# A change to a kernel

A Trainium2 kernel in raw Bass. Each change is traced through the code before it is run; then its result is given, and at the end why.

## The inputs

From the reference program:

~~~python
D_MODEL = 1024
BATCH = 1
SEQ = 256
DEPTH = 2
GRID_W = 64
CTX_LEN = 256
D_MIX = 1024
HEAD_DIM = 64
EPS = 1e-6
A_GROUPS = 4
A_WIDTH = A_GROUPS * HEAD_DIM
CHUNK = 128
B_HEADS = 8
B_KV_HEADS = 2
B_GROUP = B_HEADS // B_KV_HEADS
B_WIDTH = B_HEADS * HEAD_DIM
B_KV_WIDTH = B_KV_HEADS * HEAD_DIM
Q_BLOCK = 128
ATTN_SCALE = HEAD_DIM ** -0.5
ROPE_THETA = 10000.0
HALF_ROT = HEAD_DIM // 2
ROPE_FREQS = HALF_ROT // 2
C_HEADS = 4
C_WIDTH = C_HEADS * HEAD_DIM
M_CHUNK = 128
F_BIAS_LO = 3.0
F_BIAS_HI = 6.0
SPLIT_SIZES = (A_WIDTH, A_WIDTH, A_WIDTH,
               B_WIDTH, B_KV_WIDTH, B_KV_WIDTH, B_WIDTH,
               C_WIDTH, C_WIDTH, C_WIDTH, C_WIDTH, C_WIDTH, 4 * C_HEADS)
D_IN = 3 * A_WIDTH + 2 * B_WIDTH + 2 * B_KV_WIDTH + 5 * C_WIDTH + 4 * C_HEADS
N_MIXERS = 2
N_A_LAYERS = (DEPTH + 1) // 2
N_B_LAYERS = DEPTH // 2
ATTN_SCALE_2 = HEAD_DIM ** -0.5
A_DILATED = ((128, 1), (512, 4), (2048, 16))
A_N_GROUPS = 3
B_HEADS_2 = D_MODEL // HEAD_DIM
def setup_inputs(seed=0):
    out = dict(first_inputs(seed))
    for name, value in second_inputs(seed + 1).items():
        if name != "x":
            out[name + "_2"] = value
    return out
def setup_inputs(seed=0):
    import zlib
    import numpy as np
    out = dict(_drawn_inputs(seed))
    spreads = {}
    factors = {'b_ada': 4.506,
     'g_norm': 5.502,
     'b_s': 8.0,
     'g_q': 8.0,
     'g_k': 8.0,
     'g_head': 8.0,
     'norm_mix_2': 8.0,
     'norm_ffn_2': 4.813,
     'rel_bias_2': 4.696,
     'a_q_norm_2': 8.0,
     'a_k_norm_2': 8.0,
     'b_f_bias_2': 8.0,
     'b_q_norm_2': 8.0,
     'b_k_norm_2': 8.0,
     'router_group_b_2': 7.751,
     'router_expert_b_2': 8.0}
    for name, (base, spread) in spreads.items():
        noise = np.random.default_rng([zlib.crc32(name.encode()), seed]).standard_normal(out[name].shape)
        drawn = base * np.exp(spread * noise) if base else spread * noise
        out[name] = __import__('jax').numpy.asarray(drawn.astype(out[name].dtype))
    for name, factor in factors.items():
        out[name] = (out[name] * factor).astype(out[name].dtype)
    return out
~~~

## The kernel

This version passes the check below. Parts that the changes do not touch are left out, as marked.

~~~python
from contextlib import ExitStack
import numpy as np
import concourse.bass as bass
from concourse import mybir
F32 = mybir.dt.float32
F32R = mybir.dt.float32r
ALU = mybir.AluOpType
ACT = mybir.ActivationFunctionType
AX = mybir.AxisListType
D = 1024
KB = D // 128
T = 4
LAT = (2, 3)
# ... lines 14 to 19 left out
D_IN = 3344
AU, AV, AZ, BQ, BK, BV, BZ, CQ, CK, CV, CO, CZ, CG = 0, 256, 512, 768, 1280, 1408, 1536, 2048, 2304, 2560, 2816, 3072, 3328
RING = 6
SLOT = 2048
GELU = 0.7978845608028654
N_EXP = 16
CONV = 3
FF = 256
PLACES = ((0,), (0, 1), (1,), (1,))
EXPERTS = [(s, e) for e in range(4) for s in (1, 0, 2, 3)]
MOE_UNITS = [(x, t) for x, (s, _) in enumerate(EXPERTS) for t in PLACES[s]]
MOE_ITEMS = [(0, 0), (0, 1)] + [it for x in range(1, N_EXP) for it in ((x, 0), (x, 1), (x - 1, 2))] + [(N_EXP - 1, 2)]
R_HOT, R_G16, R_LOGITS = 72, 192, 256
CHUNKS = [(3072, 3344), (1024, 1536), (512, 1024), (0, 512), (2048, 2560), (2560, 3072), (1536, 2048)]
CTX_LAST = [(3328, 3344), (1280, 1536), None, None, (2304, 2560), (2560, 2816), None]
# ... lines 35 to 38 left out
NK = 1230
# ... lines 40 to 51 stand in the diff
    return [(a, b, ([f for x, y, f in EVICT_BY if x <= a and b <= y] + [ACT.Copy])[0]) for a, b in zip(cuts, cuts[1:])]
def max_steps(group):
    t0, blocks, _ = group
    return [(t, a) for t in range(2) for a in range(2)] if blocks == 4 else [(None, a) for a in range(2)]
def ring_items():
    items = []
    def chunk(kind, layer, lo, hi):
        for half in range(2):
            items.append((kind, layer, lo, hi, half))
# ... lines 61 to 63 left out
    for n in range(len(CHUNKS)):
# ... lines 65 to 68 left out
        if n + 1 < len(CHUNKS):
            items.append(("win", 0, *CHUNKS[n + 1], 1))
    for c in MODS_DURING[0]:
# ... lines 72 to 77 stand in the diff
            chunk(kind, layer, c * 512, c * 512 + 512)
    for c in MODS_DURING[1]:
# ... lines 80 to 82 left out
    for half in range(2):
        for g in range(3):
# ... lines 85 to 93 stand in the diff
    items.append(("moe", 0))
# ... lines 95 to 100 stand in the diff
    items.append(("moe", 1))
    return items
def build(nc, A, out):
    es = ExitStack()
    with es:
        def sb(name, cols, rows=128):
# ... lines 107 to 113 left out
        XT = sb("XT", KB * 512).rearrange("p (k n) -> p k n", k=KB)
        p_at = nc.sbuf_base
        Pf = sb("P", T * D_IN)
        P = Pf.rearrange("p (t d) -> p t d", t=T)
        q_at = nc.sbuf_base
# ... lines 119 to 123 left out
        acc_at = nc.sbuf_base
        acc = sb("acc", 4 * 512).rearrange("p (a s n) -> p a s n", a=2, s=2)
        def split(name, cols, at):
# ... lines 127 to 133 stand in the diff
        GR = GRf.rearrange("p (s d) -> p s d", s=2)
# ... lines 135 to 141 left out
        M1 = sb("M1", 96).rearrange("p (l s j) -> p l s j", l=2, s=2)
        M2 = sb("M2", 96).rearrange("p (l j) -> p l j", l=2)
        A1 = sb("A1", 32).rearrange("p (l s j) -> p l s j", l=2, s=2)
# ... lines 145 to 158 left out
        pt_at = nc.sbuf_base
# ... lines 160 to 171 stand in the diff
        YP = split("YP", 2 * KB * 256, xt_at).rearrange("p (s k n) -> p s k n", s=2, k=KB)
        PH = split("PH", 12288, p_at)
        OH = split("OH", 2048, x_at)
        ps = es.enter_context(nc.psum_tensor("ps", [128, 4096], F32))[:, :]
        hankel = nc.dram_tensor("hankel", [2, 3, 48, HANKEL], F32).ap()
        def bank(b, lo=0, hi=512):
            return ps[:, b * 512 + lo:b * 512 + hi]
# ... lines 179 to 205 left out
        def S(name):
            if name not in sem:
                sem[name] = es.enter_context(nc.semaphore(name))
            return sem[name]
# ... lines 210 to 213 left out
        for name in ("const_in", "rows_in", "rows_late", "x_in", "oh_in", "chain_dve", "chain_act", "pe_freed", "dve_freed",
                     "vec_T", "vec_cols", "silu_e", "silu_done", "ada_sums", "ada_cols", "mods_done",
                     "sq_sum", "xs", "xs_T", "xt_act", "xt_dve", "proj", "evict", "a2d", "d2a", "p2d", "d2p",
                     "p2a", "a2p", "row_scores", "row_max", "row_sum", "row_log", "max_rows", "max_T", "shift_rows", "scores", "probs",
# ... lines 218 to 224 stand in the diff
        class Count:
            def __init__(self):
                self.n = {}
            def up(self, name, k=1):
                self.n[name] = self.n.get(name, 0) + k
                return self.n[name]
# ... lines 231 to 233 left out
        for it in items:
            flat += [it + item for item in MOE_ITEMS] if it[0] == "moe" else [it]
        index = {}
        for n, it in enumerate(flat):
            index[it] = n
        def slot(n):
            return ring[:, (n % RING) * SLOT:(n % RING + 1) * SLOT]
        def item_ready(eng, n):
            eng.wait_ge(full[n % RING], 16 * fills[n])
        fills, per_slot = [], [0] * RING
        for n, it in enumerate(flat):
            per_slot[n % RING] += 2 if it[0] == "moe" and it[3] < 2 else 1
            fills.append(per_slot[n % RING])
        def dma_item(sp, n):
# ... lines 248 to 252 left out
            else:
                kind, layer, lo, hi, half = it
                w = A[{"ada": "w_ada", "ada2": "w_ada_2", "win": "w_in", "wout": "w_out", "awin": "a_w_in_2",
                       "awout": "a_w_out_2", "bwin": "b_w_in_2", "bwout": "b_w_out_2"}[kind]]
                src = w[layer, half * 512:half * 512 + 512, lo:hi].rearrange("(k p) n -> p k n", p=128)
# ... lines 258 to 264 stand in the diff
                ada_items += 1
# ... lines 266 to 271 left out
            first = len(it) < 5 or it[4] == 0
# ... lines 273 to 281 stand in the diff
                    units_at[n] = units
# ... lines 283 to 323 left out
        def wout_block(q):
# ... lines 325 to 331 stand in the diff
            if 2 <= kb < 6:
# ... lines 333 to 450 left out
        def block_weights(kind, l, chunks, k, n):
            lo = chunks[n][1]
            it = index[(kind, l, lo, lo + 512, k // 4)]
# ... lines 454 to 466 stand in the diff
        SHIFT1 = [split(f"SHIFT1_{n}", 512, p_at + 4 * (2 * n * D_IN + AV)) for n in range(2)]
# ... lines 468 to 478 left out
        def dilated_chunks(half):
            out_ = []
            for g in range(3):
                lo = g * 3072 + half * 512
                out_ += [("q", lo, DQT[:, 4 * g:4 * g + 4, :]), ("k", lo + 1024, DKT[:, 4 * g:4 * g + 4, :]),
                         ("v", lo + 2048, DV[:, :, g])]
            return out_
        def forget_chunks():
            return [(kind, 1024 * a + 512 * h, (FQT[:, 4 * h:4 * h + 4, :], FKT[:, 4 * h:4 * h + 4, :],
                                                 FV[:, :, h, 64:1088].rearrange("p t (h n) -> p t h n", h=8)[:, :, :, 0:64])[a])
                    for a, kind in enumerate("qkv") for h in range(2)]
# ... lines 490 to 712 left out
        def dve_block2(dve, c, invert_rstd, link, to, tt, ts, from_act, from_pe, ada_ops, ada_cols, pending, mods, norm, row_max, split_max, columns_of, out_proj, v):
# ... lines 714 to 730 left out
            def qkv(item_kind, chunks, first, mod=None, beside={}):
# ... lines 732 to 736 left out
                for n in range(len(chunks) + 1):
                    if before in ("q", "k"):
                        for t in range(2):
                            dve.wait_ge(S("evict"), c.up("evict"))
# ... lines 741 to 747 left out
                    if n == len(chunks):
# ... lines 749 to 755 stand in the diff
# ... lines 756 to 765 left out
                    if mod and n % 3 == 2:
                        for _ in ops:
# ... lines 768 to 774 stand in the diff
# ... lines 775 to 783 left out
            def moe(i):
# ... lines 785 to 901 left out
# ... lines 902 to 909 stand in the diff
                    tt(YG[:, place, cols], bank(4 + 2 * place + n), GR[:, 0, cols], ALU.mult).then_inc(S("yg"), 1)
                for x, (s, e) in enumerate(EXPERTS):
                    us = [(t, 2 * (x % 2) + t, unit_moe(i, x, t)) for t in PLACES[s]]
# ... lines 913 to 959 left out
            def finals(p, b):
                dve.wait_ge(S("pv"), c.at("pv"))
# ... lines 962 to 969 stand in the diff
                    tt(lo, w, hi.bitcast(F32), ALU.subtract).then_inc(S("wo_lo_dve"), 1)
                def pair_low(p):
                    o, hi, lo = pair_hi_lo(p)
                    dve.wait_ge(S("o_hi"), p + 1)
                    tt(lo, o, hi.bitcast(F32), ALU.subtract).then_inc(S("o_lo"), 1)
# ... lines 975 to 1011 left out
                for _ in ops:
# ... lines 1013 to 1020 stand in the diff
# ... lines 1021 to 1055 left out
                out_of(7)
# ... lines 1057 to 1063 stand in the diff
            moe(0)
            norm(LAT, lambda s: A2[:, 1, 0, :], lambda s: M2[:, 1, 0:8], dst=XR)
            entrance("bwin", forget_chunks(), 18, 2)
            dve.wait_ge(S("evict"), c.up("evict", 2))
# ... lines 1068 to 1074 left out
            def sums_of_log_sigmoid():
                dve.wait_ge(S("cums"), 1)
                link(v.tensor_copy(CUM, bank(6, 384, 416).rearrange("p (t h) -> p t h", t=2)))
                link(v.memset(NCUM.bitcast(F32), 0.0))
# ... lines 1079 to 1085 stand in the diff
        def pe_block2(pe, c, mm, tp, keep_warm, ada, norm_by_tile, unit, project, from_dve, head, max_rows_transposed, row_bank, gate_rows, out_proj, gate_sets):
# ... lines 1087 to 1091 left out
            def qkv(item_kind, chunks, first, x, mod=False, beside={}):
# ... lines 1093 to 1097 left out
                for n in range(len(chunks)):
                    us = [c.up("proj") - 1 for _ in range(2)]
                    pe.wait_ge(S("evict"), us[1] - 3)
                    for k in range(8):
# ... lines 1102 to 1106 left out
                        for t in range(2):
                            ins = passes(bank(us[t] % 4), lambda s: tokens[n][t][:, s, k],
                                         lambda s: b[:, s], k == 0, k == 7)
                            if k == 7:
                                ins.then_inc(S("proj"), 1)
                        if k < 7:
                            ins.then_inc(S("b_used"), 1)
                        if k == 2 and n in beside:
                            beside[n]()
                        if k == 5 and before in ("q", "k"):
                            pe.wait_ge(S("o_used"), c.at("o_used"))
                            from_dve()
                            pe.wait_ge(S("a2p"), c.at("a2p"))
                            for t in range(2):
                                for a in range(4):
                                    ins = tp(bank(4 + t, 128 * a, 128 * a + 128),
# ... lines 1123 to 1130 stand in the diff
            def out_part(kind, g_col, pairs_ready):
                us = [(c.up("outp") - 1, t, n) for t in LAT for n in range(2)]
# ... lines 1133 to 1518 left out
                           for z in (ST, VWf[:, 0:260], VWf[:, 260:520])]
# ... lines 1520 to 1525 stand in the diff
# ... lines 1526 to 1531 left out
            pool.dma_start(hankel.rearrange("a g c j -> c (a g) j"),
                           Qf[0:48, 0:6 * HANKEL].rearrange("c (g j) -> c g j", g=6)).then_inc(S("hk_out"), 16)
            pool.wait_ge(S("hk_out"), 16)
            chained = 1
            def high(q):
# ... lines 1537 to 1540 left out
                if q >= 4:
                    name, value = win_block_used(q - 4)
                    pool.wait_ge(S(name), value)
# ... lines 1544 to 1546 left out
            for q in range(56):
                if q < 55:
                    high(q + 1)
# ... lines 1550 to 1556 stand in the diff
                        at = 16 * d + 4 * j
# ... lines 1558 to 1564 stand in the diff
                            item_ready(pool, it)
                        if q >= 4:
                            name, value = wout_block_used(q - 4)
                            pool.wait_ge(S(name), value)
# ... lines 1569 to 1571 left out
                        nc.gpsimd.tensor_tensor(lo, w, hi.bitcast(F32), ALU.subtract).then_inc(S("wout_lo"), 1)
            pool_block2(pool)
        @block.scalar
        def _(act):
# ... lines 1576 to 1608 left out
            def first_rows():
                for t in range(T):
                    act.wait_ge(S(f"x_in_{t}"), 16)
                    link(s_.activation(XS[:, t, :], X[:, t, :], ACT.Square, accum_out=ss[:, t:t + 1]))
                s_.activation(rstd, ss, ACT.Sqrt, scale=1.0 / D, bias=eps).then_inc(S("a2d"), 1)
                from_dve()
                for t in range(T):
                    s_.activation(XS[:, t, :], X[:, t, :], ACT.Identity, scale=rstd[:, t:t + 1]
                                  ).then_inc(S("xs"), 1)
            def normalized_rows(tiles):
                roots_ready()
                for t in tiles:
                    act.wait_ge(S("x_tile"), c.up("x_tile"))
                    link(s_.activation(XS[:, t, :], X[:, t, :], ACT.Square, accum_out=ss[:, t:t + 1]))
                    s_.activation(rstd[:, t:t + 1], ss[:, t:t + 1], ACT.Sqrt, scale=1.0 / D, bias=eps
                                  ).then_inc(S("a2d"), 1)
                    from_dve()
                    s_.activation(XS[:, t, :], X[:, t, :], ACT.Identity, scale=rstd[:, t:t + 1]
                                  ).then_inc(S("xs"), 1)
# ... lines 1628 to 1642 left out
            def norm(tiles, scale, shift, mods=0, dst=None):
                normalized_rows(tiles)
                if mods:
                    act.wait_ge(S("mods_done"), mods)
                transposed_rows(tiles, scale, shift, dst)
# ... lines 1648 to 1650 left out
            def transposed_block(k, tiles, scale, shift, dst=None):
                act.wait_ge(S("xs_T"), c.up("xs_T", 2) - 1)
                for s in ((0, 1) if len(tiles) == 4 else (0,)):
                    lo, hi = (256, 512) if s == 0 else (0, 256)
# ... lines 1655 to 1669 stand in the diff
                    if k + 2 < KB:
                        transposed_block(k + 2, range(T), scale, shift)
                    high(k)
                    high(k + 1)
            def evict(dst, src):
                u = c.up("evict") - 1
                act.wait_ge(S("proj"), u + 1)
                s_.activation(dst, src(bank(u % 4)), ACT.Copy).then_inc(S("evict"), 1)
            def from_dve():
                act.wait_ge(S("d2a"), c.up("d2a"))
            def tanh(dst, src, scale=0.5):
                s_.activation(dst, src, ACT.Tanh, scale=scale).then_inc(S("a2d"), 1)
# ... lines 1682 to 1684 left out
            def post(l, ci, L):
                if ci == 0:
                    from_dve()
                    link(s_.activation(BB[:, 0:32], BB[:, 0:32], ACT.Exp, scale=-1.0))
                    s_.activation(BB[:, 0:32], BB[:, 0:32], ACT.Ln, bias=ones[:, 0:1]).then_inc(S("a2d"), 1)
                elif ci == 2:
                    rstd_small(hr, hs, HD)
                elif ci == 4:
                    rstd_small(lnv, lnv, HD)
# ... lines 1694 to 1710 left out
            def attention_block1(l, logs):
# ... lines 1712 to 1724 left out
                for u in range(units):
# ... lines 1726 to 1731 left out
# ... lines 1732 to 1757 stand in the diff
# ... lines 1758 to 1762 left out
                act.wait_ge(S("evict"), c.at("evict"))
                attention_block1(l, [(q, h) for q in range(8) if q % 4 >= 2 or l == 0 for h in range(4)])
                for n in range(len(mlstm_units(l))):
                    act.wait_ge(S("z_T"), 8 * l + n + 1)
                    if n >= 2:
                        act.wait_ge(S("num"), 8 * l + n - 1)
                    s_.activation(E[:, n % 2, 0:512], bank(4 + n % 2), ACT.Copy).then_inc(S("z_T_sb"), 1)
# ... lines 1770 to 1794 left out
        def _(dve):
# ... lines 1796 to 1848 left out
            def ada(kind, l, ch):
                for _ in ada_ops(kind, l, ch):
                    pass
                ada_cols()
                a = c.up("ada") - 1
                pending.append((kind, l, ch, a, bank(6 + a % 2, 0, 8)))
            def ada_cols():
                if pending:
                    kind, l, ch, a, b = pending.pop()
                    dve.wait_ge(S("ada_cols"), a + 1)
                    src = b.rearrange("p (s j) -> p s j", s=2)
                    if kind == "ada":
                        link(tt(M1[:, l, :, 4 * ch:4 * ch + 4], src,
                                rows(VB[:, l * 24 + 4 * ch:l * 24 + 4 * ch + 4], 2), ALU.add))
                    else:
                        link(tt(M2[:, l, 4 * ch:4 * ch + 4], src[:, 0, :],
                                VD[:, l * 48 + 4 * ch:l * 48 + 4 * ch + 4], ALU.add))
# ... lines 1866 to 1894 left out
            def norm(tiles, scale, shift, dst=None):
                for k in range(1, KB, 2):
                    transposed_block(k, tiles, scale, shift, dst)
            def transposed_block(k, tiles, scale, shift, dst=None):
                dve.wait_ge(S("xs_T"), c.up("xs_T", 2))
                for s in ((0, 1) if len(tiles) == 4 else (0,)):
                    lo, hi = (256, 512) if s == 0 else (0, 256)
# ... lines 1902 to 1910 stand in the diff
                low(0)
                low(1)
                for k in (2, 4, 6):
                    if k + 2 < KB:
                        transposed_block(k + 3, range(T), scale, shift)
                    low(k)
                    low(k + 1)
# ... lines 1918 to 1981 left out
            def post(l, ci, L):
                if ci == 0:
                    gates(l)
                elif ci == 2:
                    qk_norm(l)
                elif ci == 4:
                    layer_norm_v(L)
                elif ci == 5:
                    link(ts(P[:, :, CK:CV], P[:, :, CK:CV], 0.125))
                    for t in range(T):
                        link(v.tensor_copy(VX[:, t, :, 0:64], P[:, t, CV:CO].rearrange("p (h d) -> p h d", h=4)))
                        link(v.memset(VX[:, t, :, 64:65], 1.0))
# ... lines 1994 to 2008 left out
            def columns_of(kind, l, ch, b):
                pending.append((kind, l, ch, c.up("ada") - 1, b))
                ada_cols()
            def attention_block1(l, gate_exponents):
                groups, chunks, steps = GROUPS[l], MODS_DURING[l], row_steps(l)
                ops = (op for ch in chunks for op in ada_ops("ada2", 0, ch))
# ... lines 2015 to 2034 left out
                    to("o_used", v.tensor_copy(P[:, t0:t0 + 2, BQ + 256 * kv:BQ + 256 * kv + 256],
                                               bank(4).rearrange("p (t n) -> p t n", t=2)))
# ... lines 2037 to 2099 left out
            def block1(l):
                def sums_and_gated_values(L):
# ... lines 2102 to 2118 left out
                    from_pe()
# ... lines 2120 to 2129 stand in the diff
                    units = 4 if (l == 0 or CTX_LAST[k]) else 2
# ... lines 2131 to 2136 left out
                    dve.wait_ge(S("evict"), c.up("evict", units))
# ... lines 2138 to 2221 left out
                to("d2p", tt(y, y, x3, ALU.mult))
# ... lines 2223 to 2228 stand in the diff
                return ps[:, 1024 * (n % 2):1024 * (n % 2) + 1024].rearrange("p (r c) -> p r c", r=2)[:, :, 0:2 * width] \
# ... lines 2230 to 2312 left out
        def _(pe):
# ... lines 2314 to 2327 left out
            def ada(sides, to=None):
                a, n = c.up("ada") - 1, c.up("ada_dve")
                pe.wait_ge(S("dve_freed"), 2 * n)
                to = bank(6 + a % 2, 0, 8) if to is None else to
                for s in range(sides):
                    for j in range(4):
                        ins = mm(to[:, 4 * s + j:4 * s + j + 1], acc[:, n % 2, n // 2 % 2, 128 * j:128 * j + 128],
                                 ones[:, 0:1], start=True, stop=True)
                ins.then_inc(S("ada_cols"), 1)
# ... lines 2337 to 2357 left out
            def norm(tiles, blocks=range(KB)):
                for k in blocks:
                    for t in tiles:
                        if k == 0:
                            pe.wait_ge(S("xs"), c.up("xs"))
                        ins = tp(bank(k, 128 * t, 128 * t + 128), XS[:, t, 128 * k:128 * k + 128])
                    ins.then_inc(S("xs_T"), 1)
                if k == KB - 1:
                    c.up("xt_act", 4)
# ... lines 2367 to 2373 stand in the diff
                    for k in blocks:
# ... lines 2375 to 2389 left out
                transposes(tiles[-1], range(KB))
# ... lines 2391 to 2398 stand in the diff
                    pe.wait_ge(S("evict"), u - 3)
                fill(bank(u % 4)).then_inc(S("proj"), 1)
            def project(b, t, its, lo, hi, width, kk=4, lhs=lambda kb, t: XT[:, kb, 128 * t:128 * t + 128], blocks=range(KB)):
                for half, n in enumerate(its):
                    item_ready(pe, n)
                    w = slot(n)[:, 0:kk * width].rearrange("p (k n) -> p k n", k=kk)
                    for k in range(kk):
                        if half * kk + k not in blocks:
                            continue
# ... lines 2408 to 2435 stand in the diff
                return slice(64 * i, 64 * i + 64)
# ... lines 2437 to 2631 left out
            def block1(l):
                L = list(range(T)) if l == 0 else list(LAT)
                n = len(L)
                pe.wait_ge(S("mods_done"), l + 1)
# ... lines 2636 to 2642 stand in the diff
# ... lines 2643 to 2655 left out
                def largest():
                    from_dve()
# ... lines 2658 to 2680 stand in the diff
                        from_dve()
# ... lines 2682 to 2767 left out
        for half, at in ((0, s // 64), (1, s % 64)):
# ... lines 2769 to 2813 left out
~~~

## The check

Each version is built for the chip and then run in the instruction-level simulator with its race detector on. The run must end, and the outputs must be finite and agree with the reference within bounds. A version can fail by a data race, a semaphore race, a deadlock, NaN or inf, wrong values, a read of memory that it has not written, or a refusal by the build. The simulator fills memory that was never written with NaN and refuses most reads of bytes that still belong to an earlier tile. The race detector takes semaphore waits and drains, with what follows from them, as order. Queue order serves between TensorE's matmuls and transposes, except in the row-tile case below; on another engine it does not order a compute instruction's write after an earlier compute instruction's read, whatever the distance. It also counts as data races, when nothing orders them, two engines on one PSUM bank and 32-partition quadrant, reads included; two matmuls from different row tiles of one tiling mode into one bank and quadrant; and two Pool instructions in which different Q7 cores both read or both write the same 16 partitions, the cores being counted from each operand's start partition. A wait on an engine's compute instruction covers its earlier compute instructions. Most reads of SBUF or PSUM bytes last written under another tensor's name are refused, padding included.

## Change 1, to the kernel above

~~~diff
--- before.py
+++ after.py
@@ -40,12 +40,16 @@
 HANKEL = 384
 DILATION = ((128, 1), (512, 4), (2048, 16))
 MODS_BEHIND = ({0: (('ada', 0, 4), ('ada', 0, 5)), 1: (('ada', 1, 0),), 2: (('ada', 1, 1), ('ada', 1, 2)), 3: (('ada', 1, 3),), 4: (('ada', 1, 4), ('ada', 1, 5))},
-               {0: (('ada2', 0, 3),), 1: (('ada2', 0, 4),), 2: (('ada2', 0, 5),), 3: (('ada2', 0, 6),), 4: (('ada2', 0, 7),), 5: (('ada2', 0, 8),), 6: (('ada2', 0, 9),)})
-MODS_DURING = ((0, 1, 2), (10, 11))
+               {1: (('ada2', 0, 4),), 2: (('ada2', 0, 5),), 4: (('ada2', 0, 6),), 5: (('ada2', 0, 7),)})
+MODS_DURING = ((0, 1, 2), (8, 9))
+MODS_OUT = ((3,), ())
+MODS_DILATED = ((((0, 10), (0, 11), (1, 0)), ((1, 1), (1, 6), (1, 7))), (((1, 2), (1, 3), (1, 4)), ((1, 5), (1, 8), (1, 9))))
+MODS_FORGET = ((1, 10), (1, 11))
 GROUPS = ([(2, 4, 0), (2, 4, 1), (0, 2, 0), (0, 2, 1)], [(2, 4, 0), (2, 4, 1)])
 UNITS_BLOCK1 = 20
 OUTPUTS_BLOCK1 = 6
 SIDE_CHUNK = (6, 5)
+SIDE_BLOCKS = ((1, 3, 5), (4, 5, 6))
 EVICT_BY = ((0, 512, ACT.Gelu_apprx_tanh), (512, 768, ACT.Silu), (1536, 2048, ACT.Silu), (2816, 3072, ACT.Sigmoid), (3072, 3328, ACT.Silu))
 def evict_parts(lo, hi):
     cuts = sorted({lo, hi} | {x for a, b, _ in EVICT_BY for x in (a, b) if lo < x < hi})
@@ -72,6 +76,8 @@
         chunk("ada2", 0, c * 512, c * 512 + 512)
     for n in range(2):
         chunk("wout", 0, n * 512, n * 512 + 512)
+    for c in MODS_OUT[0]:
+        chunk("ada2", 0, c * 512, c * 512 + 512)
     for n, (lo, hi) in enumerate(CHUNKS):
         chunk("win", 1, lo, hi)
         for kind, layer, c in MODS_BEHIND[1].get(n, ()):
@@ -85,9 +91,10 @@
             for part in range(3):
                 lo = g * 3072 + part * 1024 + half * 512
                 chunk("awin", 0, lo, lo + 512)
-            chunk("ada2", 1, (6 * half + g) * 512, (6 * half + g) * 512 + 512)
-        for c in range(6 * half + 3, 6 * half + 6):
-            chunk("ada2", 1, c * 512, c * 512 + 512)
+            l, c = MODS_DILATED[half][0][g]
+            chunk("ada2", l, c * 512, c * 512 + 512)
+        for l, c in MODS_DILATED[half][1]:
+            chunk("ada2", l, c * 512, c * 512 + 512)
     for half in range(2):
         for n in range(2):
             items.append(("awout", 0, n * 512, n * 512 + 512, half))
@@ -95,6 +102,9 @@
     items.append(("bwf", 0))
     for c in range(6):
         chunk("bwin", 0, c * 512, c * 512 + 512)
+        if c % 3 == 2:
+            l, m = MODS_FORGET[c // 3]
+            chunk("ada2", l, m * 512, m * 512 + 512)
     for half in range(2):
         for n in range(2):
             items.append(("bwout", 0, n * 512, n * 512 + 512, half))
@@ -127,7 +137,7 @@
             return nc.alloc_sbuf_tensor_at(name, [128, cols], F32R, offset=at)[:, :]
         WP = split("WP", CONV * 2 * SLOT, p_at).rearrange("p (c s n) -> p c s n", c=CONV, s=2)
         XP = split("XP", 2 * KB * 256, q_at).rearrange("p (s k n) -> p s k n", s=2, k=KB)
-        OWH = split("OWH", 2048, acc_at).rearrange("p (c n) -> p c n", c=4)
+        OWH = [split(f"OWH_{n}", 512, p_at + 4 * (t * D_IN + at)) for n, (t, at) in enumerate(((2, AV), (3, AV), (2, CK), (3, CK)))]
         HP = split("HP", 2 * 1024, acc_at).rearrange("p (s n) -> p s n", s=2)
         gr_at = nc.sbuf_base
         GRf = sb("GR", 2 * D)
@@ -160,12 +170,15 @@
         PTf = sb("PT", 2 * 768)
         PT = PTf.rearrange("p (a n) -> p a n", a=2)
         VX = sb("VX", 16 * 65).rearrange("p (t h n) -> p t h n", t=4, h=4)
+        vw_at = nc.sbuf_base
         VWf = sb("VW", 8 * 65)
         VW = VWf.rearrange("p (d h n) -> p d h n", d=2, h=4)
         ST = sb("ST", 4 * 65)
         WB = [split(f"WB_{i}", 2048, at).rearrange("p (c s n) -> p c s n", c=2, s=2)
               for i, at in enumerate((gr_at, pt_at + 4 * 1024))]
         WH = split("WH", 4 * 512, gr_at).rearrange("p (c n) -> p c n", c=4)
+        WH1 = [split(f"WH1_{i}", 512, at) for i, at in
+               enumerate((q_at + 4 * 4096, q_at + 4 * 4608, pt_at + 4 * 1024, vw_at))]
         WL = split("WL", RING * SLOT, ring_at).rearrange("p (c n) -> p c n", c=RING)
         XH = split("XH", KB * 512, q_at).rearrange("p (k n) -> p k n", k=KB)
         XL = split("XL", KB * 512, xt_at).rearrange("p (k n) -> p k n", k=KB)
@@ -218,7 +231,7 @@
                      "pv", "o_used", "xs_hi", "xs_lo", "w0_hi", "w0_lo", "rounded", "wout_lo", "wout_used", "y_gated", "yq_hi", "yo_lo", "gate_rows", "gate_rows_sb", "yT", "yT_act", "yT_dve", "outp", "out_first", "wo_hi", "wo_lo", "wo_lo_dve", "o_hi", "o_lo", "hk_ps", "hk_sb", "hk_out", "hk_in",
                      "moe_gu", "moe_exp", "moe_hid", "moe_T", "moe_hT", "w_hi", "w_lo", "w_used", "h_lo", "x_hi", "x_lo",
                      "out_done", "chain_pool", "gf_in", "rel_in", "moe_dve", "vec_in", "ada_used", "ada_rows_sb", "ada_sums_done", "ada_cols0", "x_in_0", "x_in_1", "x_in_2", "x_in_3",
-                     "zm_exp", "b_hi", "b_lo", "b_used", "y_hi", "y_lo", "gains", "xt_hi", "xt_lo", "win_lo", "win_used",
+                     "win_hi", "zm_exp", "b_hi", "b_lo", "b_used", "y_hi", "y_lo", "gains", "xt_hi", "xt_lo", "win_lo", "win_used",
                      "groups", "perm_T", "perm_T_sb", "px", "px_act", "px_dve", "lf_abs", "lf_ln", "lf", "cums", "cums_sb", "x_tile", "gained", "moe_y", "yg", "y_rows", "logits_T", "logits_sb",
                      "args_exp", "vw", "kv", "states", "qk", "z", "z_T", "z_T_sb", "from_state", "inter", "num", "num_used"):
             S(name)
@@ -258,7 +271,7 @@
                 dst = slot(n)[:, 0:4 * (hi - lo)].rearrange("p (k n) -> p k n", k=4)
             sp.dma_start(dst, src).then_inc(s, 16)
         released, units, outs, dve_items, ada_items, mixed = [], 0, 0, 0, 0, 0
-        units_at = {}
+        units_at, win_units = {}, [[], []]
         for n, it in enumerate(flat):
             kind = it[0]
             if kind == "ada":
@@ -273,9 +286,9 @@
             if kind == "win":
                 if first:
                     units += T if it[1] == 0 or CTX_LAST[CHUNKS.index(it[2:4])] else 2
-                    if it[1] == 0:
-                        released.append(("win_used", 7 * CHUNKS.index(it[2:4]) + 4))
-                        continue
+                    win_units[it[1]].append(units)
+                    released.append(("win_used", 7 * (7 * it[1] + CHUNKS.index(it[2:4])) + 4))
+                    continue
             elif kind in ("awin", "bwin"):
                 if first:
                     units += 2
@@ -325,7 +338,7 @@
             n, k = q // 8, q % 8
             it = index[("wout", 0, n * 512, n * 512 + 512, k // 4)]
             cols = slice(512 * (k % 4), 512 * (k % 4) + 512)
-            return it, slot(it)[:, cols], OWH[:, q % 4], WL[:, it % RING, cols]
+            return it, slot(it)[:, cols], OWH[q % 4], WL[:, it % RING, cols]
         def wout_block_used(q):
             return ("outp", T) if q == 7 else ("wout_used", q + (q < 7))
         def y_parts(kb):
@@ -454,13 +467,14 @@
             return slot(it)[:, 512 * (k % 4):512 * (k % 4) + 512], it
         rounded = split("rounded", 400, p_at + 4 * 12672)
         def win_block(q):
-            lo, hi = CHUNKS[q // 8]
-            w, k = hi - lo, q % 8
-            it = index[("win", 0, lo, hi, k // 4)]
+            l, n, k = q // 56, q // 8 % 7, q % 8
+            lo, hi = CHUNKS[n]
+            w = hi - lo
+            it = index[("win", l, lo, hi, k // 4)]
             cols = slice((k % 4) * w, (k % 4) * w + w)
-            return it, slot(it)[:, cols], WH[:, q % 4, 0:w], WL[:, it % RING, cols]
+            return it, slot(it)[:, cols], (WH1[q % 4] if l else WH[:, q % 4])[:, 0:w], WL[:, it % RING, cols]
         def win_block_used(q):
-            return ("win_used", 7 * (q // 8) + q % 8 + 1) if q % 8 < 7 else ("proj", T * (q // 8 + 1))
+            return ("win_used", 7 * (q // 8) + q % 8 + 1) if q % 8 < 7 else ("proj", win_units[q // 56][q // 8 % 7])
         jrev = rounded[:, 0:128]
         ident_r, causal, both = rounded[:, 0:128], [rounded[:, 128:256], rounded[:, 256:384]], rounded[:, 384:400]
         PB = [Ef[:, 0:1024], PTf[:, 0:1024]]
@@ -749,7 +763,9 @@
                         assert before == "v"
                         break
                     if mod and n % 3 == 2:
-                        ops = ada_ops("ada2", 1, mod[n // 3])
+                        if item_kind == "bwin":
+                            ada_cols()
+                        ops = ada_ops("ada2", *mod[n // 3])
                     low(n, 4)
                     low(n, 5)
                     if before in ("q", "k"):
@@ -768,7 +784,8 @@
                             pass
                         ada_cols()
                         a = c.up("ada") - 1
-                        pending.append(("ada2", 1, mod[n // 3], a, bank(6 + a % 2, 0, 8) if n < 8 else bank(5, 0, 8)))
+                        pending.append(("ada2", *mod[n // 3], a, bank(7, 8 * (n // 3), 8 * (n // 3) + 8) if item_kind == "bwin"
+                                        else bank(6 + a % 2, 0, 8) if n < 8 else bank(5, 0, 8)))
                     before = chunks[n][0]
             def first_max(mx, hot, x, w):
                 link(v.reduce_max(mx, x, AX.X))
@@ -902,8 +919,8 @@
                 link(ts(GT, bank(7, 0, 32), 0.5))
                 low(2)
                 if i == 0:
-                    for n in range(3):
-                        columns_of("ada2", 1, 9 + n, bank(6, 256 + 8 * n, 264 + 8 * n))
+                    for n, (l, ch) in enumerate(MODS_DILATED[1][1]):
+                        columns_of("ada2", l, ch, bank(6, 256 + 8 * n, 264 + 8 * n))
                     mods("ada2", 1)
                 def gated(place, n):
                     cols = slice(512 * n, 512 * n + 512)
@@ -962,8 +979,8 @@
                 link(v.reciprocal(RINV2, b[:, 256:512]))
                 to("o_used", tt(O[:, p, :], b[:, 0:256], RINV2, ALU.mult))
             def dilated_attention(half):
-                chunks = range(6 * half + 3, 6 * half + 6)
-                ops = (op for ch in chunks for op in ada_ops("ada2", 1, ch))
+                chunks = MODS_DILATED[half][1]
+                ops = (op for l, ch in chunks for op in ada_ops("ada2", l, ch))
                 def out_low(q):
                     _, w, hi, lo = out_block("awout", q)
                     dve.wait_ge(S("wo_hi"), q + 1)
@@ -1013,8 +1030,8 @@
                     pass
                 if half == 0:
                     dve.wait_ge(S("ada_cols"), c.at("ada") + 3)
-                    for n, ch in enumerate(chunks):
-                        columns_of("ada2", 1, ch, bank(6, 8 * n, 8 * n + 8))
+                    for n, (l, ch) in enumerate(chunks):
+                        columns_of("ada2", l, ch, bank(6, 8 * n, 8 * n + 8))
             def first_inverted(t):
                 if t == 2:
                     invert_rstd([2])
@@ -1057,7 +1074,7 @@
             norm(LAT, lambda s: A2[:, 0, 0, :], lambda s: M2[:, 0, 0:8], dst=XR)
             entrance("awin", dilated_chunks(0), 0, 1)
             for half in range(2):
-                qkv("awin", dilated_chunks(half), 9 * half, range(6 * half, 6 * half + 3))
+                qkv("awin", dilated_chunks(half), 9 * half, MODS_DILATED[half][0])
                 dilated_attention(half)
             shift_logits()
             out_proj(LAT, lambda t: 0, first_inverted)
@@ -1079,7 +1096,8 @@
                 cums = bank(6, 0, 384)[0:16, :]
                 link(v.tensor_copy(NCUM[0:16, :], cums))
                 to("cums_sb", tt(NCUM[32:48, :], cums, NCUM[0:16, :].bitcast(F32), ALU.subtract))
-            qkv("bwin", forget_chunks(), 18, beside={0: log_sigmoid, 2: sums_of_log_sigmoid})
+            qkv("bwin", forget_chunks(), 18, MODS_FORGET, beside={0: log_sigmoid, 2: sums_of_log_sigmoid})
+            ada_cols()
             forget_attention()
             out_proj(LAT, lambda t: 0, first_inverted)
             moe(1)
@@ -1123,8 +1141,10 @@
                                              PTf[:, 512 * t + 128 * a:512 * t + 128 * a + 128])
                                 ins.then_inc(S("p2a"), 1)
                             c.up("a2p", 2)
-                        if k == 5 and mod and n in (4, 7):
+                        if k == 5 and mod and n in (4, 7) and item_kind == "awin":
                             ada(1)
+                        if k == 7 and n in (4, 5) and item_kind == "bwin":
+                            ada(1, bank(7, 8 * n - 32, 8 * n - 24))
                     before = chunks[n][0]
                 pe.wait_ge(S("evict"), c.at("proj"))
                 pe.wait_ge(S("a2p"), c.at("a2p"))
@@ -1520,6 +1540,9 @@
         def products_of_keys(j):
             return bank(4 + j, 0, 260).rearrange("p (d a n) -> p d a n", d=2, a=2) if j < 2 else \
                 ps[:, 2048:3072].rearrange("p (d c) -> p d c", d=2)[:, :, 260:390].rearrange("p d (a n) -> p d a n", a=2)
+        def chunk_tiles(l, n):
+            cols = [CHUNKS[n] if l == 0 or t in LAT else CTX_LAST[n] for t in range(T)]
+            return [(t, r) for t, r in enumerate(cols) if r]
         YB = [AU, AU + 128, BQ, BQ + 128, BQ + 256, BQ + 384, CO, CO + 128]
         @block.gpsimd
         def _(pool):
@@ -1550,7 +1573,14 @@
                 pool.wait_ge(S("chain_pool"), chained - (q < 55))
                 _, w, hi, lo = win_block(q)
                 nc.gpsimd.tensor_tensor(lo, w, hi.bitcast(F32), ALU.subtract).then_inc(S("win_lo"), 1)
+            def second_layer_low(q):
+                pool.wait_ge(S("win_hi"), q - 55)
+                _, w, hi, lo = win_block(q)
+                nc.gpsimd.tensor_tensor(lo, w, hi.bitcast(F32), ALU.subtract).then_inc(S("win_lo"), 1)
             for l in range(2):
+                if l == 1:
+                    for q in range(56, 112):
+                        second_layer_low(q)
                 pool.wait_ge(S("args_exp"), l + 1)
                 for j in range(3):
                     for d in range(2):
@@ -1558,7 +1588,8 @@
                         nc.gpsimd.tensor_tensor(VWS[j][:, d], VX[:, tile_of(j, d)], bc(wk[:, at:at + 4], 65), ALU.mult
                                                 ).then_inc(S("vw"), 1)
                 if l == 0:
-                    pool.wait_ge(S("ada_cols"), 3)
+                    pool.wait_ge(S("o_used"), 4)
+                    pool.wait_ge(S("kv"), 1)
                     for q in range(16):
                         it, w, hi, lo = wout_block(q)
                         if q % 4 == 0:
@@ -1655,15 +1686,15 @@
                     ins = s_.activation(XT[:, k, lo:hi] if dst is None else dst[:, k, :], bank(k, lo, hi), ACT.Identity,
                                         scale=scale(s)[:, k:k + 1], bias=shift(s)[:, k:k + 1])
                 ins.then_inc(S("xt_act"), 1)
-            def first_layer_rows(scale, shift):
+            def split_rows(l, scale, shift):
                 def high(k):
-                    act.wait_ge(S("xt_act" if k % 2 == 0 else "xt_dve"), k // 2 + 1)
+                    act.wait_ge(S("xt_act" if k % 2 == 0 else "xt_dve"), 4 * l + k // 2 + 1)
                     s_.activation(XH[:, k], XT[:, k], ACT.Copy).then_inc(S("xt_hi"), 1)
-                first_rows()
-                act.wait_ge(S("mods_done"), 1)
+                act.wait_ge(S("mods_done"), l + 1)
                 transposed_block(0, range(T), scale, shift)
                 transposed_block(2, range(T), scale, shift)
-                act.wait_ge(S("hk_out"), 16)
+                if l == 0:
+                    act.wait_ge(S("hk_out"), 16)
                 high(0)
                 high(1)
                 for k in (2, 4, 6):
@@ -1732,26 +1763,47 @@
                     for q, h in logs[each * u:each * u + each]:
                         z = ZM[:, q, 128 * h:128 * h + 128]
                         s_.activation(z, z, ACT.Exp, bias=NMT[:, 4 * q + h:4 * q + h + 1]).then_inc(S("zm_exp"), 1)
+            def second_layer_high(n, k):
+                if n == len(CHUNKS):
+                    return
+                q = 56 + 8 * n + k
+                it, w, hi, _ = win_block(q)
+                if k % 4 == 0:
+                    item_ready(act, it)
+                if q >= 60:
+                    name, value = win_block_used(q - 4)
+                    act.wait_ge(S(name), value)
+                s_.activation(hi, w, ACT.Copy).then_inc(S("win_hi"), 1)
             def block1(l):
                 L = list(range(T)) if l == 0 else list(LAT)
                 if l == 0:
                     act.wait_ge(S("const_in"), 16)
-                if l == 0:
-                    first_layer_rows(lambda s: A1[:, 0, s, :], lambda s: M1[:, 0, s, 0:8])
+                    first_rows()
                 else:
-                    norm(range(T), lambda s: A1[:, l, s, :], lambda s: M1[:, l, s, 0:8], mods=l + 1)
+                    act.wait_ge(S("num"), 8)
+                    for k in range(4):
+                        second_layer_high(0, k)
+                    normalized_rows(range(T))
+                split_rows(l, lambda s: A1[:, l, s, :], lambda s: M1[:, l, s, 0:8])
                 for k, (lo, hi) in enumerate(CHUNKS):
+                    if l == 1:
+                        for kk in range(4, 8):
+                            second_layer_high(k, kk)
+                        if k > 0:
+                            post(l, k - 1, L)
+                        for kk in range(3):
+                            second_layer_high(k + 1, kk)
                     for f in {f for _, _, f in evict_parts(lo, hi)} - {ACT.Copy}:
                         link(s_.activation(warm, eps, f))
-                    for t in range(T):
-                        rng = (lo, hi) if (t >= 2 or l == 0) else CTX_LAST[k]
-                        if rng:
-                            u = c.up("evict") - 1
-                            act.wait_ge(S("proj"), u + 1)
-                            for a, b, f in evict_parts(*rng):
-                                ins = s_.activation(P[:, t, a:b], bank(u % 4, a - rng[0], b - rng[0]), f)
-                            ins.then_inc(S("evict"), 1)
-                    if k < 6:
+                    for n, (t, rng) in enumerate(chunk_tiles(l, k)):
+                        u = c.up("evict") - 1
+                        act.wait_ge(S("proj"), u + 1)
+                        for a, b, f in evict_parts(*rng):
+                            ins = s_.activation(P[:, t, a:b], bank(u % 4, a - rng[0], b - rng[0]), f)
+                        ins.then_inc(S("evict"), 1)
+                        if l == 1 and n == 0:
+                            second_layer_high(k + 1, 3)
+                    if k < 6 and l == 0:
                         post(l, k, L)
                 for a in range(4):
                     evict(QT[:, a, L[0] * 128:512], lambda b: b[:, L[0] * 128:512])
@@ -1902,9 +1954,9 @@
                     ins = v.tensor_scalar(XT[:, k, lo:hi] if dst is None else dst[:, k, :], bank(k, lo, hi), scale(s)[:, k:k + 1],
                                           shift(s)[:, k:k + 1], ALU.mult, ALU.add)
                 ins.then_inc(S("xt_dve"), 1)
-            def first_layer_rows(scale, shift):
+            def split_rows(l, scale, shift):
                 def low(k):
-                    dve.wait_ge(S("xt_hi"), k + 1)
+                    dve.wait_ge(S("xt_hi"), 8 * l + k + 1)
                     tt(XL[:, k], XT[:, k], XH[:, k].bitcast(F32), ALU.subtract).then_inc(S("xt_lo"), 1)
                 transposed_block(1, range(T), scale, shift)
                 transposed_block(3, range(T), scale, shift)
@@ -2120,10 +2172,7 @@
                     link(v.tensor_copy(ZA, bank(4, 192, 224)))
                     link(v.tensor_copy(MX, ZA))
                 L = list(range(T)) if l == 0 else list(LAT)
-                if l == 0:
-                    first_layer_rows(lambda s: A1[:, 0, s, :], lambda s: M1[:, 0, s, 0:8])
-                else:
-                    norm(range(T), lambda s: A1[:, l, s, :], lambda s: M1[:, l, s, 0:8])
+                split_rows(l, lambda s: A1[:, l, s, :], lambda s: M1[:, l, s, 0:8])
                 for k, (lo, hi) in enumerate(CHUNKS):
                     for kind, layer, ch in MODS_BEHIND[l].get(k, ()) if l == 1 else ():
                         ada(kind, layer, ch)
@@ -2223,6 +2272,8 @@
                 if l == 0:
                     for kb in range(4, 8):
                         low(kb)
+                    for ch in MODS_OUT[0]:
+                        ada("ada2", 0, ch)
                 out_proj(L, lambda t: 0 if t >= 2 else 1, twice_inverted if l == 1 else None, l == 0)
                 c.up("evict", 14)
             def by_half(n, width):
@@ -2367,7 +2418,7 @@
                     c.up("xt_dve", 4)
                     pe.wait_ge(S("xt_act"), 2)
                     pe.wait_ge(S("xt_dve"), 2)
-            def norm_by_tile(tiles, before_sum=0, before_last=0, before_chunks=0):
+            def norm_by_tile(tiles, before_sum=0, before_last=0, before_chunks=0, banks=KB):
                 complete = c.up("x_tile", len(tiles))
                 last = 128 * tiles[-1]
                 def warm_blocks(blocks):
@@ -2391,8 +2442,8 @@
                 if before_chunks:
                     pe.wait_ge(S("xt_act"), c.at("xt_act") + 1)
                     keep_warm(before_chunks, 0)
-                pe.wait_ge(S("xt_act"), c.up("xt_act", 4))
-                pe.wait_ge(S("xt_dve"), c.up("xt_dve", 4))
+                for name in ("xt_act", "xt_dve"):
+                    pe.wait_ge(S(name), c.up(name, 4) - (KB - banks) // 2)
             def unit(fill):
                 u = c.up("proj") - 1
                 if u >= 4:
@@ -2408,28 +2459,27 @@
                         ins = mm(b[:, 0:hi - lo], lhs(half * kk + k, t), w[:, k, lo:hi],
                                  start=(half == 0 and k == 0), stop=(half == len(its) - 1 and k == kk - 1))
                 return ins
-            def project_split(n, behind):
-                w = CHUNKS[n][1] - CHUNKS[n][0]
-                us = [c.up("proj") - 1 for _ in range(T)]
+            def project_split(l, n, behind):
+                parts = [(c.up("proj") - 1, t, r) for t, r in chunk_tiles(l, n)]
                 for k in range(KB):
-                    q = 8 * n + k
+                    q = 56 * l + 8 * n + k
                     _, _, hi, lo = win_block(q)
                     if n == 0:
-                        pe.wait_ge(S("xt_lo"), k + 1)
+                        pe.wait_ge(S("xt_lo"), 8 * l + k + 1)
                     pe.wait_ge(S("win_lo"), q + 1)
-                    for t in range(T):
-                        if k == 0 and us[t] >= 4:
-                            pe.wait_ge(S("evict"), us[t] - 3)
-                        b, cols = bank(us[t] % 4, 0, w), slice(128 * t, 128 * t + 128)
-                        mm(b, XH[:, k, cols], hi, start=(k == 0), stop=False)
-                        mm(b, XH[:, k, cols], lo, start=False, stop=False)
-                        ins = mm(b, XL[:, k, cols], hi, start=False, stop=(k == KB - 1))
+                    for u, t, r in parts:
+                        if k == 0 and u >= 4:
+                            pe.wait_ge(S("evict"), u - 3)
+                        b, cols, w = bank(u % 4, 0, r[1] - r[0]), slice(128 * t, 128 * t + 128), slice(r[0] - CHUNKS[n][0], r[1] - CHUNKS[n][0])
+                        mm(b, XH[:, k, cols], hi[:, w], start=(k == 0), stop=False)
+                        mm(b, XH[:, k, cols], lo[:, w], start=False, stop=False)
+                        ins = mm(b, XL[:, k, cols], hi[:, w], start=False, stop=(k == KB - 1))
                         if k == KB - 1:
                             ins.then_inc(S("proj"), 1)
                     if k < KB - 1:
                         ins.then_inc(S("win_used"), 1)
-                    if n == SIDE_CHUNK[0] and k in (1, 3, 5):
-                        behind[k // 2]()
+                    if n == SIDE_CHUNK[l] and k in SIDE_BLOCKS[l]:
+                        behind[SIDE_BLOCKS[l].index(k)]()
             def from_dve(n=1):
                 pe.wait_ge(S("d2p"), c.up("d2p", n))
             def head(i):
@@ -2636,7 +2686,7 @@
                 if l == 0:
                     norm(range(T), range(6, KB))
                 else:
-                    norm_by_tile(range(T), before_last=5, before_chunks=3)
+                    norm_by_tile(range(T), before_last=5, before_chunks=3, banks=4)
                 def sums_and_groups():
                     from_dve()
                     for d in range(2):
@@ -2658,23 +2708,13 @@
                     tp(bank(4, 192, 224), zmax.to_broadcast([32, 128])).then_inc(S("p2d"), 1)
                 behind = (sums_and_groups, columns_and_mixed_values, largest)
                 for k, (lo, hi) in enumerate(CHUNKS):
-                    its = [index[("win", l, lo, hi, h)] for h in range(2)]
-                    if l == 0:
-                        project_split(k, behind)
-                    for t in range(T) if l == 1 else ():
-                        r = (lo, hi) if (l == 0 or t >= 2) else CTX_LAST[k]
-                        if r:
-                            unit(lambda b: project(b, t, its, r[0] - lo, r[1] - lo, hi - lo))
-                        if k == SIDE_CHUNK[1] and t >= 1:
-                            behind[t - 1]()
+                    project_split(l, k, behind)
                     if l == 0:
                         if k > 1:
                             ada_row_cols([it[1:] for it in MODS_BEHIND[0][k - 2]])
                         for it in MODS_BEHIND[0].get(k, ()):
                             ada_rows(*it[1:])
-                    if l == 1 and k > 0:
-                        ada(1)
-                    if l == 1 and k == 6:
+                    for _ in (MODS_OUT[0] if k == 0 else MODS_BEHIND[1].get(k - 1, ())) if l == 1 else ():
                         ada(1)
                 def rows_of_z(n_, q):
                     if n_ >= 2:
~~~

### Trace

1. Hunks in order.
   - Schedules: `MODS_BEHIND[1]` keeps keys 1, 2, 4, 5; `MODS_DURING[1]` becomes (8, 9); `MODS_OUT`, `MODS_DILATED`, `MODS_FORGET`, `SIDE_BLOCKS` are new.
   - `ring_items`: ada2 chunk 3 follows wout; pairs (l, c) replace layer 1; two chunks join bwin.
   - `OWH` moves from `acc` to P tiles 2 and 3 at AV and CK. `WH1` gets four 512-float buffers. Semaphore `win_hi` is new.
   - `win_units`, `win_block`, `win_block_used`: layer 1 as q = 56..111.
   - DVE `qkv`, `moe`, `dilated_attention`: pairs and bank 7. PE `qkv`: two ada sums in bank 7.
   - Pool: 56 layer-1 lows; the wout start waits on `o_used` and `kv`.
   - Act and DVE: `split_rows`, `second_layer_high`. PE: `banks=4`, `project_split(l, ...)`, ada order.

2. Ring order around layer 1. Counting from the wout halves: wout 0-3, ada3 4-5, c0 6-7, c1 8-9, ada4 10-11, c2 12-13, ada5 14-15, c3 16-17, c4 18-19, ada6 20-21, c5 22-23, ada7 24-25, c6 26-27. Item n needs item n-6 released.
   - ada3 (4, 5) replaces the last `MODS_DURING[0]` chunk, which DVE has used, so `ada("ada2", 0, ch)` before `out_proj` does not wait on wout.
   - Item 16 needs 10, used by DVE at k=1; item 20 needs 14, used at DVE k=2; item 26 needs 20, used at DVE k=4.
   - Act asks for item 26 at its k=5, when chunk 4 has been evicted. DVE k=4 needs only chunk 3 evicted. No cycle.

3. Could the highs deadlock with PE?
   - `second_layer_high(0, 0..3)` has q = 56..59, below 60, so no reuse wait. q=60 waits `win_used` 7*7+0+1 = 50, which PE gives after chunk 0 block 0. PE needs `xt_lo` 9, and act runs `split_rows` before that wait.
   - A middle trip, act k=5: highs (5, 4..7) wait on PE blocks 0..3 of chunk 5; those highs were issued at act k=4. Then highs (6, 0..2) wait on blocks 4..6.
   - (6, 3), q=107, has q-4=103, so it waits `proj` of `win_units[1][5]`, after one tile's eviction. PE finishes chunk 5 in four banks without the remaining evictions.
   - The last call, n = 7, returns at once.
   - `chunk_tiles(1, 2)` gives only tiles 2 and 3, with `win_units` growing by 2, as `units` does. The counts agree.

4. Side work in chunk 5. PE calls `behind` at k = 4, 5, 6, each after the `win_used` increment, so act's highs (6, 0..2) do not need later side results. DVE at k=5 waits in `ada_cols()` for key 4's sums, which PE issues after chunk 5. Does that hold back the `from_dve` in chunk 5? The before version has the same pairing: key 4 summed after PE chunk 5, side inside chunk 5. The DVE issue place is in left-out lines, but the change leaves this dependence as it was; had the side followed that wait, the earlier kernel would have hung. No new cycle appears.

5. Ada counts. DVE issues ch 3 before `out_proj`, then keys 1, 2, 4, 5: five. PE issues one at k=0, then k = 2, 3, 5, 6: five. DVE's k=1 pops ch 3 after PE chunk 0. Layer 0's ada2 total before the dilated block goes from 12 to 10, an even shift, and both sides derive bank and accumulator from counters.

6. PSUM in layer 1's norm. `banks=4` gives a wait at up(4) - 2, so blocks 0..3 are evicted before `project_split` uses banks 0..3. Banks 4..7 may still be read by act and DVE while PE writes 0..3, which are different banks. The first write to bank 6 or 7, by `ada(1)` after chunk 0, follows `xt_lo` 16. That follows `xt_hi` 16 and so the last `xt_act` and `xt_dve`. The PSUM hazard, same bank and quadrant by two engines as the Trainium skill's PSUM page states, does not arise.

7. `XH`, `WL`. `high(k)` waits 4*l + k//2 + 1 and `low` waits 8*l + k + 1; each norm gives four per side. `WL` lies on the ring slot and Pool subtracts in place after `win_hi`, which follows act's read. Release `7*(7*l+n)+4` follows PE's use of half 0.

8. `WH1`. PT[1024:1536] is exactly 512 floats; VW has 520, so both fit. Layer 0 readers: act first waits `num` 8, a late PE mark that covers earlier PE reads. Is Pool's layer-1 write of VW ordered after PE's read of q=111? Pool waits `args_exp` 2, issued by act; if act issues it after evicting chunk 6 it follows `proj`. That line is left out. The Q tail (4096..5120) is likewise set by left-out lines. A printed fault does not follow.

9. `OWH`. Four 512-float pieces over AV..768 and CK..2816 of tiles 2 and 3. `OWH_0` coincides with `SHIFT1_1`, read by attention; `o_used` 4 comes after all four groups of layer 0. CK is read by the key products, and Pool waits `kv` 1; whether one increment covers all products is left out. `YB` names AU, BQ and CO, none in these columns. Layer 1 evictions rewrite all of 256..768 and 2304..2816 under P, after later `proj`. `acc` is then free for ada3.

10. Block 2 values. Layer 1's scale and shift (1,0..3) and (1,6..9) arrive by `moe(0)`, before `mods("ada2", 1)`; (0,10) and (0,11) arrive in dilated half 0, before the layer-0 expert gate; (1,10) and (1,11) before `moe(1)`. The column triple (1,5), (1,8), (1,9) sits in bank 6 at 256 + 8n in the old order.

11. Bank 7 in forget. DVE: n=2 gives 0:8, n=5 gives 8:16. PE: n=4 gives 8*4-32 = 0, n=5 gives 8. At n=5 DVE first reads 0:8, then makes the second sums; PE's second write waits `dve_freed` for those, so it is after the read. Can PE's n=4 sums be late? DVE's n=5 start waits on PE n=4 k=7, whose lows are already issued. DVE's last read, `ada_cols()` after `qkv`, precedes `forget_attention`; which banks PE opens with there is left out.

12. Operands: act Copy into F32R and Pool subtract on SBUF are the forms layer 0 uses; Pool touches no PSUM. Every printed suspicion closes. The riskiest access is the layer-1 `WH1_3` buffer over VW, held by `num` 8 at its first write and `args_exp` 2 before Pool rewrites it. The forecast is a pass, with remaining doubt on a race in the left-out lines.

Verdict before the run: it passes the check (chance of passing: 69 in 100).

### Result

The version passed the check. It also gave the right result on a Trainium2 chip.

## Why change 1 passed

A near version failed with a data race:

~~~text
PsumBankConflict: PSUM bank conflict (core 0): DVE READ(ps) and the earlier PE WRITE(ps) both use PSUM bank 7, partitions 0-31, and nothing orders them: the earlier instruction is PE instruction #5377 and engine DVE is only synchronized with PE instructions through #5349.
Prior Instruction I-13775 :  PE Matmult out=[dt.float32@ps_set+3595:[[4096, 128], [1, 1]]] in=[dt.float32@K_set+768:[[1230, 128], [1, 1]], dt.float32@acc_set+384:[[2048, 128], [1, 128]]] start_tensor_calc=True stop_tensor_calc=True tile_size=(128, 128) tile_position=(0, 0)  update:S[ada_cols]++1
[cut]
~~~

From that version to this one:

~~~diff
--- before.py
+++ after.py
@@ -764,4 +764,6 @@
                         break
                     if mod and n % 3 == 2:
+                        if item_kind == "bwin":
+                            ada_cols()
                         ops = ada_ops("ada2", *mod[n // 3])
                     low(n, 4)
~~~

The tightest place is forget's column sums, where both sets share PSUM bank 7. DVE files them at `bank(7, 8 * (n // 3), ...)`: 0:8 at n = 2, 8:16 at n = 5. PE writes 0:8 in n = 4 and 8:16 in n = 5, the second time after waiting `dve_freed`, which comes from DVE's second `ada_ops`.

The rule is in the stated check and the PSUM page: two engines on one bank and quadrant must be ordered, whatever the columns. The added `if item_kind == "bwin": ada_cols()` makes DVE read 0:8 before it starts the second sums. PE's second write waits for those sums, so it follows the read.

Without that line, the first read of 0:8 comes in the `ada_cols()` after the second ops. By then PE may write 8:16. That read waits for `ada_cols` of the first set only, so nothing orders it after the second write. The message fits: element 3595 is 7*512 + 11, column 3 of the 8:16 set, its operand at `acc_set+384` is block j = 3, and it updates `ada_cols`. DVE is synchronized with PE only through #5349, before #5377. That the DVE read is of 0:8 is likely; the message does not print it.

The trace in hindsight. The forecast was right. Step 11 decided it: "at n=5 DVE first reads 0:8, then makes the second sums; PE's second write waits `dve_freed`". The near version confirms that this read is what the order hangs on. The last step named `WH1_3` as the riskiest access instead of bank 7.

Recounted: 3595 lies in bank 7; q = 107 waits on chunk 5's entry; five ada sums on each side; ada2 total 12 becomes 10.

Steps 4, 8, 9 and 11 rested partly on left-out lines: DVE's side place, the `args_exp` order, the `kv` count and the banks PE opens with in `forget_attention`. The pass settles these doubts for the simulator; the chip gave the right result.

To carry over. When deferred PSUM results of two rounds are put in one bank, check that the first round's read precedes whatever releases the other engine's second write, or that it waits for that second write; disjoint columns of one bank and quadrant do not separate engines.
